# A change to a kernel

A Trainium2 kernel in raw Bass. Each change is traced through the code before it is run; then its result is given, and at the end why.

## The inputs

From the reference program:

~~~python
D_MODEL = 1024
BATCH = 1
SEQ = 256
DEPTH = 4
N_MIXERS = 3
HEAD_DIM = 64
N_HEADS = D_MODEL // HEAD_DIM
MIX_WIDTH = N_HEADS * HEAD_DIM
ROT_DIM = HEAD_DIM // 4
ROPE_THETA = 500000.0
Q_BLOCK = 128
IDX_HEADS = 8
IDX_DIM = 64
IDX_ROT = IDX_DIM // 4
TOPK_MAX = 256
DSA_BLOCK = 32
FOX_HEADS = N_HEADS
MLA_HEADS = N_HEADS
MLA_NOPE = 64
MLA_ROPE = 32
MLA_V = 64
Q_LORA = 384
KV_LORA = 256
D_FF = 2816
ALPHA = (2.0 * DEPTH) ** 0.25
BETA = (8.0 * DEPTH) ** -0.25
LN_EPS = 1e-5
RMS_EPS = 1e-6
N_DSA = (DEPTH + 2) // 3
N_FOX = (DEPTH + 1) // 3
N_MLA = DEPTH // 3
DSA_IN = 3 * MIX_WIDTH + IDX_HEADS * IDX_DIM + IDX_DIM + IDX_HEADS
FOX_IN = 3 * MIX_WIDTH + FOX_HEADS
MLA_IN = Q_LORA + KV_LORA + MLA_ROPE
DEPTH_2 = 1
ATTN_SCALE = HEAD_DIM ** -0.5
SWA_HEADS = 8
SWA_KV_HEADS = 2
SWA_WINDOW = 128
SWA_Q = SWA_HEADS * HEAD_DIM
SWA_KV = SWA_KV_HEADS * HEAD_DIM
SSM_WIDTH = 512
SSM_GROUP = 16
SSM_GROUPS = SSM_WIDTH // SSM_GROUP
SSM_STATE = 64
DT_MIN = 0.001
def setup_inputs(seed=0):
    out = dict(first_inputs(seed))
    for name, value in second_inputs(seed + 1).items():
        if name != "x":
            out[name + "_2"] = value
    return out
def setup_inputs(seed=0):
    import zlib
    import numpy as np
    out = dict(_drawn_inputs(seed))
    spreads = {}
    factors = {'mla_q_norm_g': 8.0,
     'mla_kv_norm_g': 8.0,
     'norm_mix_2': 5.933,
     'sinks_2': 44.072,
     'lam_re_2': 64.0,
     'lam_im_2': 37.856,
     'log_step_2': 39.736,
     'b_re_2': 54.056,
     'b_im_2': 53.712,
     'c_re_2': 54.224,
     'c_im_2': 53.064,
     'norm_ffn_2': 8.699,
     'norm_final_2': 7.992}
    for name, (base, spread) in spreads.items():
        noise = np.random.default_rng([zlib.crc32(name.encode()), seed]).standard_normal(out[name].shape)
        drawn = base * np.exp(spread * noise) if base else spread * noise
        out[name] = __import__('jax').numpy.asarray(drawn.astype(out[name].dtype))
    for name, factor in factors.items():
        out[name] = (out[name] * factor).astype(out[name].dtype)
    return out
~~~

## The kernel

This version passes the check below. Parts that the changes do not touch are left out, as marked.

~~~python
from contextlib import ExitStack
import numpy as np
import concourse.bass as bass
from concourse import mybir
F32 = mybir.dt.float32
F32R = mybir.dt.float32r
ALU = mybir.AluOpType
ACT = mybir.ActivationFunctionType
AX_X = mybir.AxisListType.X
P = 128
S = 256
NT = S // P
DM = 1024
KT = DM // P
DEPTH = 4
NH = 16
DH = 64
DFF = 2816
FIT = DFF // 256
DFF2 = 4096
QL, KVL, RP = 384, 256, 32
MD = DH + RP
# ... lines 23 to 33 left out
FK = DFF2 // 256
# ... lines 35 to 61 left out
NORMED = dict(var_ready=2, rstd_ready=2, nmr_ready=2, xn_act=2, xn_dve=2)
TURNED = dict(t_done=4, xt_dve=4, xt_act=4, xh_ready=4, xl_ready=4, cx_ready=4)
MADE = {
# ... lines 65 to 79 stand in the diff
    "vector": {},
    "scalar": {},
    "gpsimd": dict(rope_done=1),
}
def stages_plan():
# ... lines 85 to 87 left out
        plan.append(dict(kind="ffn", w=0, layer=layer, units=3 * FIT))
        plan.append(dict(kind="norm", g=3 * layer, eps=4 * LN_EPS, c=ALPHA))
# ... lines 90 to 97 left out
        plan.append(dict(kind="attn", mix=mix, layer=layer, j=layer // 3, units=units))
        plan.append(dict(kind="oproj", layer=layer, units=4))
        plan.append(dict(kind="norm", g=3 * layer + 1, eps=LN_EPS, c=2 * ALPHA))
        plan.append(dict(kind="ffn", w=1, layer=layer, units=3 * FIT))
        plan.append(dict(kind="norm", g=3 * layer + 2, eps=4 * LN_EPS,
                         c=2 * ALPHA, bare=layer == DEPTH - 1))
    plan += [
        dict(kind="lift"),
        dict(kind="norm", g=12, eps=RMS_EPS, rms=True),
        dict(kind="attn", mix="col", units=6),
        dict(kind="ssm_in", units=2),
        dict(kind="ssm"),
        dict(kind="glu", units=2),
        dict(kind="branches", units=18),
        dict(kind="oproj2", units=4),
        dict(kind="norm", g=13, eps=RMS_EPS, rms=True, keep=True),
        dict(kind="ff", units=2 * FK),
        dict(kind="final", eps=RMS_EPS, rms=True),
    ]
    unit, base = 0, {name: n for names in CREDITS.values() for name, n in names.items()}
    for n, st in enumerate(plan):
# ... lines 119 to 144 left out
    slot, before, nth, ahead = [], [], [], []
# ... lines 146 to 158 left out
class Chain:
    def __init__(self, eng, sem):
        self.eng, self.sem, self.n = eng, sem, 0
    def link(self, ins):
        ins.then_inc(self.sem, 1)
        self.n += 1
    def wait(self):
        self.eng.wait_ge(self.sem, self.n)
    def step(self, ins):
        self.link(ins)
        self.wait()
def build(nc, a, out, plan, n_units):
    T = tables()
    with ExitStack() as ctx:
# ... lines 173 to 175 left out
        def sem(name):
            if name not in sems:
                sems[name] = ctx.enter_context(nc.semaphore(name))
            return sems[name]
# ... lines 180 to 186 left out
        xh = sb("xh", [P, KT, S], F32R)
        xl = sb("xl", [P, KT, S], F32R)
        cx = sb("cx", [P, KT, S])
        oh = sb("oh", [P, KT, S], F32R)
        ol = sb("ol", [P, KT, S], F32R)
# ... lines 192 to 222 left out
        mhalf = sb("mhalf", [P, 2])
        halfpi = sb("halfpi", [P, 1])
        st6 = sb("st6", [P, NT, 2, 6])
        mv = sb("mv", [P, NT, 2])
        ve = sb("ve", [P, NT, 2])
        rstd = sb("rstd", [P, NT, 2])
# ... lines 229 to 235 left out
        esk = sb("esk", [P, 2, 2])
        cc = sb("cc", [P, 4, 2, 64])
# ... lines 238 to 244 left out
        ps = ctx.enter_context(nc.psum_tensor("ps", [P, 8, 512], F32))
        y = ps[:, 0:4, :].rearrange("p (t n) c -> p t n c", t=NT)
        def tb(st, t, k):
            first = 1 if t and st["next"]["kind"] == "ffn" else 4
# ... lines 249 to 264 left out
        NP = NH // 2
# ... lines 266 to 275 left out
        def pturn_nth(st, i):
            turned = min(i + 2, NP) if st["mix"] == "mla" else min((i + 1) // 2 + 1, NP // 2)
            return turned + i
        def qk_slot(st, i, k=0):
# ... lines 280 to 317 left out
        def split_hi(act, v):
            for u in range(split_to["hi"], min(v + 1, n_units)):
                w = widths[u]
                act.wait_ge(sem(f"loaded{slot[u]}"), 16 * nth[u])
                act.activation(hi(u)[:, 0:w], raw[:, (slot[u] + 1) % SLOTS, 0:w], ACT.Copy).then_inc(sem("hi_ready"), 1)
            split_to["hi"] = max(split_to["hi"], v + 1)
        def split_lo(dve, v):
            for u in range(split_to["lo"], min(v + 1, n_units)):
                w = widths[u]
                dve.wait_ge(sem("hi_ready"), u + 1)
                dve.tensor_tensor(lo(u)[:, 0:w], raw[:, (slot[u] + 1) % SLOTS, 0:w], hi(u)[:, 0:w].bitcast(F32),
                                  ALU.subtract).then_inc(sem("lo_ready"), 1)
            split_to["lo"] = max(split_to["lo"], v + 1)
# ... lines 331 to 408 left out
        slot, before, nth, ahead, sines_u = ring(plan, [src.shape[2] if len(src.shape) == 4 else 1 for src in units])
# ... lines 410 to 417 left out
        def attn_ahead(st, i):
            u, q = st["u"], i // 2
            if st["mix"] == "col":
                last = u + 3 + min(i, 2) if i < 3 else u + 5
            elif st["mix"] == "mla":
                last = u + 3 * q + 4 + i % 2
            else:
                last = unit_of(st, q + 1, 2) if i % 2 == 0 else unit_of(st, q + 2, 1)
            return min(last, st["end"]) + ahead[u]
# ... lines 427 to 436 left out
        def token_major(pe, o, u, c0, n, t, ks, width, k0=0, first=True, final=True, only=None):
            for i, k in enumerate(ks):
                if only is not None and i != only:
                    continue
                c = i * width + c0
                last = mm3(pe, o, xh[:, k0 + k, t * P:(t + 1) * P], xl[:, k0 + k, t * P:(t + 1) * P],
                           hi(u)[:, c:c + n], lo(u)[:, c:c + n], first and i == 0, final and i == len(ks) - 1)
            return last
        def down(pe, u, src, k0, t, c, ns=range(2)):
            for n in ns:
                c0 = c * DM + n * 512
                last = mm3(pe, y[:, t, n, :], src[0][:, k0 + c, t * P:(t + 1) * P], src[1][:, k0 + c, t * P:(t + 1) * P],
                           hi(u)[:, c0:c0 + 512], lo(u)[:, c0:c0 + 512], False, False)
            return last
        def normed(st, t):
            prev = st["prev"]
# ... lines 453 to 455 left out
        def residual(pe, cx_ready, t, ks=range(KT)):
            pe.wait_ge(sem("cx_ready"), cx_ready + 2 * t - 2)
            for k in ks:
                last = pe.matmul(y[:, t, k // 4, (k % 4) * P:(k % 4 + 1) * P],
                                 cx[:, k, t * P:(t + 1) * P], ident[:, :], is_transpose=True,
                                 start=k % 4 == 0, stop=False, skip_group_check=True)
            return last
# ... lines 463 to 467 left out
        def _(sp):
# ... lines 469 to 475 left out
            for n, (dst, name) in enumerate(consts):
                src = nc.inline_tensor(np.ascontiguousarray(T[name]), name=name + "_table").ap()
# ... lines 478 to 506 left out
        def _(pool):
            def rope(buf, off, half, table, A, H, n):
# ... lines 509 to 519 left out
                pool.tensor_tensor(x2, tmp[2], tmp[3], ALU.add).then_inc(sem("rope_done"), 1)
            for name, n in CREDITS["gpsimd"].items():
                pool.sem_inc(sem(name), n)
            pool.memset(ones[:, :], 1.0).then_inc(sem("pool_consts"), 1)
            pool.memset(mhalf[:, :], -0.5).then_inc(sem("pool_consts"), 1)
# ... lines 525 to 537 stand in the diff
                    for t in range(NT):
                        for h in range(2):
                            pool.wait_ge(sem("xt_dve"), b("xt_dve", 0) + 2 * t + h + 1)
                            pool.wait_ge(sem("xt_act"), b("xt_act", 0) + 2 * t + h + 1)
                            pool.tensor_scalar(cx[:, 4 * h:4 * h + 4, t * P:(t + 1) * P], xT[:, 4 * h:4 * h + 4, t * P:(t + 1) * P],
                                               st["c"], 1.0, ALU.mult, ALU.mult).then_inc(sem("cx_ready"), 1)
# ... lines 544 to 552 left out
                if kind == "ffn" and st["u"] == sines_u:
# ... lines 554 to 556 left out
                    A, Bk, C = (v.rearrange("p (j s) -> p j s", j=4) for v in (xn[:, 0, :], xn[:, 1, :], flat[:, 0:1024]))
# ... lines 558 to 571 left out
                if kind == "ssm":
                    pc = Chain(pool, sem("ssm_pool"))
                    for n in range(16):
# ... lines 575 to 584 left out
                        pool.tensor_tensor(h[:, 1, :], pa[:, 1, :], pb[:, 0, :], ALU.add).then_inc(sem("h_made"), 1)
                if kind == "latent":
                    for t in range(NT):
                        pool.wait_ge(sem("la_var"), t + 1)
                        pool.tensor_tensor(rstd[:, t, :], ve[:, t, :], mhalf[:, :], ALU.pow).then_inc(sem("la_rstd"), 1)
# ... lines 590 to 615 left out
        @block.scalar
        def _(act):
# ... lines 618 to 623 stand in the diff
                    act.activation(prm[:, DT, :], prm[:, LS, :], ACT.Exp).then_inc(sem("prm_act"), 1)
                if part == 1:
# ... lines 626 to 628 left out
                    act.activation(prm[:, SI, :], prm[:, PHR, :], ACT.Sin)
                    act.activation(prm[:, T0, :], prm[:, PHR, :], ACT.Abs).then_inc(sem("prm_act"), 1)
# ... lines 631 to 637 stand in the diff
                    act.activation(xn[:, t, 0:512], y[:, t, 0, :], ACT.Identity, bias=nmr[:, t:t + 1],
                                   scale=rstd[:, t, 0:1]).then_inc(sem("xn_act"), 1)
                def turned(t):
# ... lines 641 to 646 stand in the diff
                            if kind == "init":
                                last = act.activation(xT[:, k, tok], tb(st, t, k), ACT.Copy)
                            else:
                                last = act.activation((cx if st.get("bare") else xT)[:, k, tok], tb(st, t, k), ACT.Identity,
                                                      bias=0.0 if "rms" in st else shifts[:, g:g + 1], scale=gains[:, g:g + 1])
                        last.then_inc(sem("xt_act"), 1)
                        if st.get("bare"):
                            continue
                        act.wait_ge(sem("xt_dve"), b("xt_dve", 0) + m + 1)
                        act.wait_ge(sem("xt_act"), b("xt_act", 0) + m + 1)
                        act.activation(xh[:, 4 * h:4 * h + 4, tok], xT[:, 4 * h:4 * h + 4, tok], ACT.Copy).then_inc(sem("xh_ready"), 1)
                    if st.get("keep"):
                        act.wait_ge(sem("xn_dve"), b("xn_dve") + t + 1)
                        act.activation(x2[:, t, :], y[:, t, :, :].rearrange("p n c -> p (n c)"), ACT.Copy).then_inc(sem("kept"), 1)
                if kind == "init":
                    turned(0)
                    split_hi(act, 1)
                    turned(1)
                    split_hi(act, ahead[0] - 1)
# ... lines 666 to 672 stand in the diff
                    if u < n_units:
                        split_hi(act, u + ahead[u] - 1)
                if kind == "final":
                    normal(0)
                    normal(1)
                if kind == "ffn":
# ... lines 679 to 685 stand in the diff
                            if t == 0:
                                act.wait_ge(sem("h0_done"), b("h0_done", 0) + i + 1)
                            else:
                                act.wait_ge(sem("unit_used"), A(i) + 2)
# ... lines 690 to 695 stand in the diff
                        if i >= 2:
                            act.wait_ge(sem("unit_used"), D(i - 2) + 1)
                        c = 2 * (i % 2)
                        act.activation(oh[:, c:c + 2, :], ps[:, 6, :].rearrange("p (c s) -> p c s", c=2), ACT.Copy).then_inc(sem("gh_ready"), 1)
                    split_hi(act, D(FIT - 2) + ahead[u])
# ... lines 701 to 730 left out
                if kind == "latent":
                    split_hi(act, u + 2 + ahead[u])
                    act.wait_ge(sem("la_c"), 5)
                    act.activation(xh[:, 0:5, :], xT[:, 0:5, :], ACT.Copy).then_inc(sem("la_ch"), 1)
                if kind == "attn":
                    mla, col = st["mix"] == "mla", st["mix"] == "col"
                    D = MD if mla else DH
# ... lines 738 to 772 left out
                    def outp(i):
                        act.wait_ge(sem("av_done"), b("av_done", 0) + 2 * i + 2)
                        act.activation(oh[:, i, :], ps[:, 7, 0:S], ACT.Copy).then_inc(sem("oh_ready"), 1)
# ... lines 776 to 796 left out
                    for i in range(NP):
# ... lines 798 to 805 left out
                            if mla or n % 2:
                                turned_qk(n)
# ... lines 808 to 821 stand in the diff
                        act.wait_ge(sem("unit_used"), u + m + 1)
                        act.activation(qk_tm[:, 512 * m:512 * m + 512], ps[:, m, :], ACT.Copy).then_inc(sem("u_moved"), 1)
                        split_hi(act, u + m + ahead[u])
# ... lines 825 to 859 left out
                if kind == "branches":
# ... lines 861 to 868 left out
                    for m in range(4):
# ... lines 870 to 872 left out
                        act.activation(xh[:, 2 * m:2 * m + 2, :], xT[:, 2 * m:2 * m + 2, :], ACT.Copy).then_inc(sem("mix_hi"), 1)
                if kind == "ff":
# ... lines 875 to 877 left out
                    def high(i, j, k0):
# ... lines 879 to 881 left out
                        act.activation(oh[:, 2 * j:2 * j + 2, :], xT[:, 2 * j:2 * j + 2, :], ACT.Copy).then_inc(sem("fh_ready"), 1)
# ... lines 883 to 893 left out
        def _(dve):
# ... lines 895 to 899 left out
            def steps(part):
# ... lines 901 to 927 left out
                if part == 3:
# ... lines 929 to 945 left out
                    for n, (g1, g2, op) in enumerate(((fr, fi, ALU.subtract), (fi, fr, ALU.add))):
                        ch.step(tt(tmp, brr[:, 1], g2, ALU.mult))
# ... lines 948 to 974 stand in the diff
                        for k in (4 * h, 4 * h + 1):
                            g = 8 * st.get("g", 0) + k
                            if kind == "init":
                                last = dve.tensor_copy(xT[:, k, tok], tb(st, t, k))
                            else:
                                last = dve.tensor_scalar((cx if st.get("bare") else xT)[:, k, tok], tb(st, t, k), gains[:, g:g + 1],
# ... lines 981 to 999 stand in the diff
                    turned(1)
                    if u < n_units:
                        split_lo(dve, u + ahead[u] - 1)
# ... lines 1003 to 1008 stand in the diff
                        dve.tensor_tensor(xn[:, t, :], xn[:, t, :], sines[:, 0:DM], ALU.mult).then_inc(sem("out_ready"), 1)
                if kind == "ffn":
# ... lines 1011 to 1022 stand in the diff
                        c = 2 * (i % 2)
                        dve.tensor_tensor(ol[:, c:c + 2, :], ps[:, 6, :].rearrange("p (c s) -> p c s", c=2),
                                          oh[:, c:c + 2, :].bitcast(F32), ALU.subtract).then_inc(sem("gl_ready"), 1)
# ... lines 1026 to 1028 left out
                if kind == "index":
# ... lines 1030 to 1044 left out
                    ch.wait()
# ... lines 1046 to 1056 left out
                    ch.wait()
                    for r in range(TOPK // 8):
                        for t, c0, c1 in ((0, 0, P), (1, P, 3 * P)):
                            ch.link(dve.max(m8[:, t, :], acc[:, c0:c1]))
                        ch.wait()
                        for t, c0, c1 in ((0, 0, P), (1, P, 3 * P)):
                            ch.link(dve.match_replace(acc[:, c0:c1], m8[:, t, :], acc[:, c0:c1], TAKEN))
                        ch.wait()
                    ch.link(dve.tensor_scalar(bias[:, :], acc[:, :], TAKEN, NEG, ALU.not_equal, ALU.mult))
                    ch.wait()
                    ch.link(dve.tensor_tensor(bias[:, :], bias[:, :], causal[:, :], ALU.add))
                    ch.wait()
                if kind == "forget":
# ... lines 1070 to 1073 left out
                    dve.tensor_tensor(zf[:, 0], z, bc(fb[:, :], 1, [P, NT, NH]), ALU.add).then_inc(sem("fg_z"), 1)
# ... lines 1075 to 1077 left out
                    ch.wait()
# ... lines 1079 to 1083 left out
                if kind == "latent":
                    for m in range(3):
                        split_lo(dve, u + m + ahead[u])
                    def var(t):
# ... lines 1088 to 1093 left out
                        ch.wait()
# ... lines 1095 to 1115 left out
                if kind == "attn":
                    mla, col = st["mix"] == "mla", st["mix"] == "col"
                    D = MD if mla else DH
# ... lines 1119 to 1133 left out
                    def front(g):
# ... lines 1135 to 1148 left out
                        else:
                            dve.tensor_scalar(nb[:, h, :], mx[:, h, :], -(D ** -0.5), None, ALU.mult).then_inc(sem("nb_ready"), 1)
# ... lines 1151 to 1161 left out
                    def low(i):
                        dve.wait_ge(sem("oh_ready"), b("oh_ready", 0) + i + 1)
                        dve.tensor_tensor(ol[:, i, :], ps[:, 7, 0:S], oh[:, i, :].bitcast(F32), ALU.subtract).then_inc(sem("ol_ready"), 1)
# ... lines 1165 to 1199 left out
                    for i in range(NP):
# ... lines 1201 to 1205 left out
                                turned_qk(n)
                        if i + 1 < NP:
# ... lines 1208 to 1213 stand in the diff
                            values(1)
# ... lines 1215 to 1222 stand in the diff
                        split_lo(dve, u + m + ahead[u])
                if kind == "ssm":
                    ch.step(dve.memset(flat[:, :], 0.0))
# ... lines 1226 to 1246 left out
                    def ys(q):
# ... lines 1248 to 1250 left out
                        dve.scalar_tensor_tensor(out=ysT[:, q % 2, :], in0=uT[:, q, :], scalar=gains[:, 117 + q:118 + q],
                                                 in1=ps[:, 5 + q % 2, 0:S], op0=ALU.mult, op1=ALU.add).then_inc(sem("ys_made"), 1)
# ... lines 1253 to 1259 left out
                    for n in range(16):
# ... lines 1261 to 1273 left out
                        dve.tensor_tensor_scan(gv[n % 2][:, 1, :], rho, wv[:, 1, :], 0.0, ALU.mult, ALU.add).then_inc(sem("g_scan"), 1)
# ... lines 1275 to 1293 left out
                if kind == "branches":
                    tmp = rt[:, :, :].rearrange("p a c -> p (a c)")
                    for J in range(2):
                        for m in range(3):
                            split_lo(dve, u + 9 * J + m + ahead[u])
                        for g in range(6 * J, 6 * J + 6):
# ... lines 1300 to 1303 left out
                            if m and g:
                                ch.wait()
                            dve.tensor_tensor(mix if m == 0 else tmp, sv, ps[:, 2 * m + jj, :], ALU.mult).then_inc(sem("gate_used"), 1)
                            dve.wait_ge(sem("gate_used"), g + 1)
                            if m:
                                ins = dve.tensor_tensor(mix, mix, tmp, ALU.add)
# ... lines 1310 to 1315 left out
                    for m in range(4):
                        dve.wait_ge(sem("mix_hi"), m + 1)
                        dve.tensor_tensor(xl[:, 2 * m:2 * m + 2, :], xT[:, 2 * m:2 * m + 2, :],
                                          xh[:, 2 * m:2 * m + 2, :].bitcast(F32), ALU.subtract).then_inc(sem("mix_lo"), 1)
                if kind == "ff":
# ... lines 1321 to 1324 left out
                    def low(j, k0):
                        dve.wait_ge(sem("fh_ready"), k0 + 1)
                        dve.tensor_tensor(ol[:, 2 * j:2 * j + 2, :], xT[:, 2 * j:2 * j + 2, :],
                                          oh[:, 2 * j:2 * j + 2, :].bitcast(F32), ALU.subtract).then_inc(sem("fl_ready"), 1)
# ... lines 1329 to 1338 left out
        def _(pe):
            def used(ins):
                ins.then_inc(sem("unit_used"), 1)
# ... lines 1342 to 1344 left out
            def turn_norm(st, t):
                n = st["base"].get
                for h, name in ((0, "xn_act"), (1, "xn_dve")):
                    if st["kind"] == "init":
                        pe.wait_ge(sem("x_loaded"), 48)
                    else:
                        pe.wait_ge(sem(name), n(name, 0) + t + 1)
                    if t:
                        pe.wait_ge(sem("xt_dve"), n("xt_dve", 0) + h + 1)
                        pe.wait_ge(sem("xt_act"), n("xt_act", 0) + h + 1)
# ... lines 1355 to 1360 stand in the diff
                def x_ready(t, h):
# ... lines 1362 to 1370 stand in the diff
                            pe.wait_ge(sem("gl_ready"), b("gl_ready", 0) + i)
                        for c in range(2):
                            for t in range(NT):
                                last = pe.transpose(ps[:, 6, c * S + t * P:c * S + t * P + P], gt[:, t, c * P:(c + 1) * P], ident[:, :])
                        last.then_inc(sem("gt_done"), 1)
# ... lines 1376 to 1403 stand in the diff
                                if m and t == 0:
                                    last.then_inc(sem("h0_done"), 1)
                            used(last)
# ... lines 1407 to 1418 left out
                        for t in range(NT):
                            last = dn(i - 1, t, 1)
                        used(last)
                    e = FIT - 1
                    dn(e - 1, 0, 0)
# ... lines 1424 to 1449 stand in the diff
                    used(last)
                if kind == "forget":
                    for t in range(NT):
# ... lines 1453 to 1463 stand in the diff
                    used(last)
                if kind == "latent":
# ... lines 1466 to 1485 left out
                if kind == "attn":
                    mla, col = st["mix"] == "mla", st["mix"] == "col"
                    D = MD if mla else DH
# ... lines 1489 to 1558 left out
                    def scores(i):
                        for h in range(2):
# ... lines 1561 to 1564 left out
                            A = qkT[0:MD, qk_slot(st, i, h), :] if mla else qkT[DH * h:DH * h + DH, qk_slot(st, i), :]
# ... lines 1566 to 1596 left out
                    def oproj(m, c, t, ns=range(2)):
# ... lines 1598 to 1625 left out
                    else:
                        if st["mix"] == "dsa":
# ... lines 1628 to 1643 left out
                            for h in range(8):
                                t, k = h // 4, h % 4
                                last = token_major(pe, ps[:, t, :], unit_of(st, 0, 1), 0, 512, t, range(4), 512, k0=4, first=False,
                                                   final=True, only=k)
# ... lines 1648 to 1775 left out
                if kind == "oproj":
                    out_n = b("ol_ready")
                    def piece(m, c, t, ns=range(2)):
                        unit_ready(pe, u + m)
                        pe.wait_ge(sem("ol_ready"), out_n - NP + 2 * m + c + 1)
                        return down(pe, u + m, (oh, ol), 2 * m, t, c, ns)
# ... lines 1782 to 1795 stand in the diff
                    pe.wait_ge(sem("mix_lo"), 4)
                    for m in range(2):
                        unit_ready(pe, u + m)
                        for c in range(2):
                            for t in range(NT):
                                last = down(pe, u + m, (xh, xl), 2 * m, t, c)
                        used(last)
                    for t in range(NT):
                        for m in (2, 3):
# ... lines 1805 to 1812 stand in the diff
                                last.then_inc(sem("y0_done"), 1)
                if kind == "lift":
                    turn_norm(prev, 1)
# ... lines 1816 to 1822 stand in the diff
                        unit_ready(pe, u + m)
                        feature_major(pe, ps[:, m, 0:S], u + m, 0, KT, 256)
                        used(feature_major(pe, ps[:, m, S:], u + m, P, KT, 256))
# ... lines 1826 to 1892 left out
                if kind == "ff":
                    def up(j, k0, v):
                        unit_ready(pe, v)
                        if k0 >= 3:
                            pe.wait_ge(sem("relu_done"), k0 - 2)
                        feature_major(pe, ps[:, 4 + j, 0:S], v, 0, KT, 256)
                        used(feature_major(pe, ps[:, 4 + j, S:], v, P, KT, 256))
# ... lines 1900 to 1910 left out
                    for k0 in range(FK - 1):
# ... lines 1912 to 1916 left out
                        for c in range(2):
                            for t in range(NT):
                                last = down(pe, v + 1, (oh, ol), 2 * (k0 % 3), t, c)
                        used(last)
# ... lines 1921 to 1928 stand in the diff
                                last.then_inc(sem("y0_done"), 1)
# ... lines 1930 to 1934 left out
def kernel(**inputs):
# ... lines 1936 to 1946 left out
    plan, n_units = stages_plan()
# ... lines 1948 to 1950 left out
~~~

## The check

Each version is built for the chip and then run in the instruction-level simulator with its race detector on. The run must end, and the outputs must be finite and agree with the reference within bounds. A version can fail by a data race, a semaphore race, a deadlock, NaN or inf, wrong values, a read of memory that it has not written, or a refusal by the build. The simulator fills memory that was never written with NaN and refuses most reads of bytes that still belong to an earlier tile.

## Change 1, to the kernel above

~~~diff
--- before.py
+++ after.py
@@ -65,15 +65,15 @@
     "init": TURNED,
     "norm": NORMED | TURNED,
     "final": NORMED,
-    "ffn": dict(h0_done=FIT, silu_done=2 * FIT, g_made=2 * FIT, gt_done=FIT, gh_ready=FIT, gl_ready=FIT, y0_done=1),
+    "ffn": dict(h0_done=FIT, silu_done=2 * FIT, g_made=2 * FIT, gt_done=FIT, gh_ready=FIT, gl_ready=FIT, y0_done=1, y_half=2),
     "attn": dict(s_filled=NH, masked=NH, nb_ready=NH, exp_done=NH, rs_ready=NH, p_ready=NH,
                  av_done=NH, oh_ready=NH // 2, ol_ready=NH // 2),
     "index": dict(rope_done=2),
     "latent": dict(rope_done=1),
-    "oproj": dict(y0_done=1),
-    "oproj2": dict(y0_done=1),
-    "ff": dict(y0_done=1),
-    "lift": dict(y0_done=2),
+    "oproj": dict(y0_done=1, y_half=2),
+    "oproj2": dict(y0_done=1, y_half=2),
+    "ff": dict(y0_done=1, y_half=2),
+    "lift": dict(y0_done=2, y_half=2),
 }
 CREDITS = {
     "tensor": {},
@@ -525,13 +525,13 @@
             pool.memset(halfpi[:, :], float(np.float32(np.pi / 2))).then_inc(sem("pool_consts"), 1)
             pool.wait_ge(sem("pool_consts"), 3)
             for st in plan:
-                kind, B, u = st["kind"], st["base"], st["u"]
+                kind, B, u, prev = st["kind"], st["base"], st["u"], st["prev"]
                 b = B.get
                 ropes = b("rope_done") - 1
                 if kind in ("norm", "final"):
                     for t in range(NT):
                         pool.wait_ge(sem("var_ready"), b("var_ready", 0) + t + 1)
-                        pool.tensor_tensor(rstd[:, t, 0:1], ve[:, t, 0:1], mhalf[:, 0:1], ALU.pow).then_inc(sem("rstd_ready"), 1)
+                        pool.tensor_scalar(rstd[:, t, 0:1], mv[:, t, 1:2], st["eps"], -0.5, ALU.add, ALU.pow).then_inc(sem("rstd_ready"), 1)
                 if kind == "ffn" and u == 0:
                     pool.wait_ge(sem("consts"), N_CONSTS)
                 if kind in ("norm", "init") and "rms" not in st and not st.get("bare"):
@@ -618,6 +618,7 @@
             for name, n in CREDITS["scalar"].items():
                 act.sem_inc(sem(name), n)
             act.wait_ge(sem("pool_consts"), 3)
+            act.activation(esk[:, 0, :], mhalf[:, :], ACT.Identity)
             def steps(part):
                 if part == 0:
                     act.wait_ge(sem("gains_ready"), 2)
@@ -631,7 +632,7 @@
                     act.wait_ge(sem("prm_act"), 3)
                     act.activation(prm[:, CO, :], prm[:, T0, :], ACT.Sin, scale=-1.0, bias=halfpi[:, :]).then_inc(sem("prm_act"), 1)
             for st in plan:
-                kind, B, u = st["kind"], st["base"], st["u"]
+                kind, B, u, prev = st["kind"], st["base"], st["u"], st["prev"]
                 b = B.get
                 def normal(t):
                     act.wait_ge(sem("nmr_ready"), b("nmr_ready", 0) + t + 1)
@@ -641,6 +642,8 @@
                     tok = slice(t * P, (t + 1) * P)
                     for h in range(2):
                         m = 2 * t + h
+                        if kind == "init" and m == 1:
+                            split_hi(act, 0)
                         act.wait_ge(sem("t_done"), b("t_done", 0) + m + 1)
                         for k in (4 * h + 2, 4 * h + 3):
                             g = 8 * st.get("g", 0) + k
@@ -666,7 +669,7 @@
                 if kind == "norm":
                     normal(0)
                     turned(0)
-                    if u < n_units and ahead[u] == 2:
+                    if u < n_units and (ahead[u] == 2 or prev["kind"] == "oproj"):
                         split_hi(act, u + 1)
                     normal(1)
                     turned(1)
@@ -679,7 +682,8 @@
                     A, D = ffn_units(u)
                     for i in range(FIT):
                         split_hi(act, A(i) + ahead[u])
-                        split_hi(act, A(i) + 1 + ahead[u])
+                        if i:
+                            split_hi(act, A(i) + 1 + ahead[u])
                         if u == 0 and i in (3, 4):
                             steps(i - 3)
                         for t in range(NT):
@@ -690,6 +694,8 @@
                             if i:
                                 act.wait_ge(sem("g_made"), b("g_made", 0) + 2 * i - 1 + t)
                             act.activation(sg[:, t, :], ps[:, 4 + t, 0:256], ACT.Silu).then_inc(sem("silu_done"), 1)
+                        if i == 0:
+                            split_hi(act, A(0) + 1 + ahead[u])
                         if 0 < i < FIT - 1:
                             split_hi(act, D(i - 1) + ahead[u])
                         act.wait_ge(sem("gt_done"), b("gt_done", 0) + i + 1)
@@ -808,14 +814,16 @@
                         if mla and q + 1 < NG:
                             latents(q + 1, 1 + i % 2)
                         turned_p(i)
+                        split_hi(act, attn_ahead(st, i))
                         if i + 1 < NP:
                             exps(2 * i + 2)
                             exps(2 * i + 3)
                         if mla and i % 2 and q + 2 < NG:
                             latents(q + 2, 0)
                         outp(i)
-                        split_hi(act, attn_ahead(st, i))
-                if kind in ("oproj", "oproj2"):
+                if kind == "oproj":
+                    split_hi(act, u + 1 + ahead[u])
+                if kind == "oproj2":
                     split_hi(act, u + 2 + ahead[u])
                 if kind == "ssm_in":
                     for m in range(2):
@@ -948,27 +956,31 @@
                         ch.step(tt(bb[:, n], brr[:, 0], g1, ALU.mult))
                         ch.step(tt(bb[:, n], bb[:, n], tmp, op))
             for st in plan:
-                kind, B, u = st["kind"], st["base"], st["u"]
+                kind, B, u, prev = st["kind"], st["base"], st["u"], st["prev"]
                 b = B.get
+                def first_stats(t):
+                    dve.wait_ge(sem("y_half"), B["y_half"] - 2 + t + 1)
+                    ch.link(dve.bn_stats(st6[:, t, 0, :], y[:, t, 0, :]))
                 def stats(t):
                     name, v = normed(st, t)
                     dve.wait_ge(sem(name), v)
-                    for n in range(2):
-                        ch.link(dve.bn_stats(st6[:, t, n, :], y[:, t, n, :]))
+                    ch.link(dve.bn_stats(st6[:, t, 1, :], y[:, t, 1, :]))
                     ch.wait()
-                    ch.link(dve.bn_aggr(mv[:, t, :], st6[:, t, :, :].rearrange("p a b -> p (a b)")))
-                    ch.wait()
+                    last = dve.bn_aggr(mv[:, t, :], st6[:, t, :, :].rearrange("p a b -> p (a b)"))
                     if "rms" in st:
-                        ch.step(dve.scalar_tensor_tensor(out=mv[:, t, 1:2], in0=mv[:, t, 0:1], scalar=mv[:, t, 0:1],
-                                                         in1=mv[:, t, 1:2], op0=ALU.mult, op1=ALU.add))
-                    dve.tensor_scalar(ve[:, t, 0:1], mv[:, t, 1:2], st["eps"], None, ALU.add).then_inc(sem("var_ready"), 1)
+                        ch.step(last)
+                        last = dve.scalar_tensor_tensor(out=mv[:, t, 1:2], in0=mv[:, t, 0:1], scalar=mv[:, t, 0:1],
+                                                        in1=mv[:, t, 1:2], op0=ALU.mult, op1=ALU.add)
+                        last.then_inc(sem("var_ready"), 1)
+                    if "rms" not in st:
+                        last.then_inc(sem("var_ready"), 1)
                     dve.wait_ge(sem("rstd_ready"), b("rstd_ready", 0) + t + 1)
                     dve.scalar_tensor_tensor(out=nmr[:, t:t + 1], in0=mv[:, t, 0:1], scalar=0.0 if "rms" in st else -1.0,
                                              in1=rstd[:, t, 0:1], op0=ALU.mult, op1=ALU.mult).then_inc(sem("nmr_ready"), 1)
                     dve.wait_ge(sem("nmr_ready"), b("nmr_ready", 0) + t + 1)
                     dve.tensor_scalar(xn[:, t, 512:], y[:, t, 1, :], rstd[:, t, 0:1], nmr[:, t:t + 1],
                                       ALU.mult, ALU.add).then_inc(sem("xn_dve"), 1)
-                def turned(t):
+                def turned(t, between=None):
                     tok = slice(t * P, (t + 1) * P)
                     for h in range(2):
                         dve.wait_ge(sem("t_done"), b("t_done", 0) + 2 * t + h + 1)
@@ -981,19 +993,29 @@
                                                          0.0 if "rms" in st else shifts[:, g:g + 1], ALU.mult, ALU.add)
                         last.then_inc(sem("xt_dve"), 1)
                     if st.get("bare"):
+                        if between:
+                            between()
                         return
                     for h in range(2):
+                        if h and between:
+                            between()
                         dve.wait_ge(sem("xh_ready"), b("xh_ready", 0) + 2 * t + h + 1)
                         dve.tensor_tensor(xl[:, 4 * h:4 * h + 4, tok], xT[:, 4 * h:4 * h + 4, tok],
                                           xh[:, 4 * h:4 * h + 4, tok].bitcast(F32), ALU.subtract).then_inc(sem("xl_ready"), 1)
                 if kind == "init":
-                    turned(0)
+                    turned(0, lambda: split_lo(dve, 0))
                     split_lo(dve, 1)
                     turned(1)
                     split_lo(dve, ahead[0] - 1)
                 if kind == "norm":
+                    first_stats(0)
                     stats(0)
-                    turned(0)
+                    if prev["kind"] == "oproj":
+                        turned(0)
+                        split_lo(dve, u + 1)
+                        first_stats(1)
+                    else:
+                        turned(0, lambda: first_stats(1))
                     stats(1)
                     if u < n_units and ahead[u] == 2:
                         split_lo(dve, u + 1)
@@ -1003,6 +1025,7 @@
                 if kind == "final":
                     dve.wait_ge(sem("gain_in"), 16)
                     for t in range(NT):
+                        first_stats(t)
                         stats(t)
                         dve.wait_ge(sem("xn_act"), b("xn_act") + t + 1)
                         dve.wait_ge(sem("xn_dve"), b("xn_dve") + t + 1)
@@ -1011,12 +1034,15 @@
                     A, D = ffn_units(u)
                     for i in range(FIT):
                         split_lo(dve, A(i) + ahead[u])
-                        split_lo(dve, A(i) + 1 + ahead[u])
+                        if i:
+                            split_lo(dve, A(i) + 1 + ahead[u])
                         for t in range(NT):
                             dve.wait_ge(sem("silu_done"), b("silu_done", 0) + 2 * i + t + 1)
                             if i and t == 0:
                                 dve.wait_ge(sem("gt_done"), b("gt_done", 0) + i)
                             dve.tensor_tensor(gt[:, t, :], sg[:, t, :], ps[:, 4 + t, 256:512], ALU.mult).then_inc(sem("g_made"), 1)
+                        if i == 0:
+                            split_lo(dve, A(0) + 1 + ahead[u])
                         if 0 < i < FIT - 1:
                             split_lo(dve, D(i - 1) + ahead[u])
                         dve.wait_ge(sem("gh_ready"), b("gh_ready", 0) + i + 1)
@@ -1208,6 +1234,7 @@
                             front(2 * i + 2)
                             front(2 * i + 3)
                         turned_p(i)
+                        split_lo(dve, attn_ahead(st, i))
                         if mla and q + 1 < NG:
                             latent_values(q + 1, 1 + i % 2)
                         if col and i == 2:
@@ -1215,8 +1242,9 @@
                         if not mla and not col and i % 2 == 0 and q + 1 < NG:
                             values(q + 1)
                         low(i)
-                        split_lo(dve, attn_ahead(st, i))
-                if kind in ("oproj", "oproj2"):
+                if kind == "oproj":
+                    split_lo(dve, u + 1 + ahead[u])
+                if kind == "oproj2":
                     split_lo(dve, u + 2 + ahead[u])
                 if kind in ("ssm_in", "glu"):
                     for m in range(2):
@@ -1355,6 +1383,13 @@
                     for k in range(4 * h, 4 * h + 4):
                         last = pe.transpose(tb(st, t, k), xn[:, t, k * P:(k + 1) * P], ident[:, :])
                     last.then_inc(sem("t_done"), 1)
+            def by_columns(piece):
+                for c in range(2):
+                    last = piece(c, [0])
+                last.then_inc(sem("y_half"), 1)
+                for c in range(2):
+                    last = piece(c, [1])
+                return last
             for st in plan:
                 kind, B, u, prev = st["kind"], st["base"], st["u"], st["prev"]
                 b = B.get
@@ -1362,9 +1397,9 @@
                     pe.wait_ge(sem("xl_ready"), b("xl_ready") - 3 + 2 * t + h)
                 if kind == "ffn":
                     A, D = ffn_units(u)
-                    def up(i, m, t):
+                    def up(i, m, t, only=None):
                         return token_major(pe, ps[:, 4 + t, :], A(i) + m, 0, 512, t, range(4), 512,
-                                           k0=4 * m, first=m == 0, final=m == 1)
+                                           k0=4 * m, first=m == 0, final=m == 1, only=only)
                     def gturn(i):
                         pe.wait_ge(sem("g_made"), b("g_made", 0) + 2 * i + 2)
                         if i:
@@ -1376,28 +1411,32 @@
                     def dn_ready(i):
                         unit_ready(pe, D(i))
                         pe.wait_ge(sem("gl_ready"), b("gl_ready", 0) + i + 1)
-                    def dn(i, t, c):
-                        return down(pe, D(i), (oh, ol), 2 * (i % 2), t, c)
+                    def dn(i, t, c, ns=range(2)):
+                        return down(pe, D(i), (oh, ol), 2 * (i % 2), t, c, ns)
                     if prev["kind"] == "init":
                         turn_norm(prev, 0)
                     x_ready(0, 0)
                     unit_ready(pe, A(0))
                     up(0, 0, 0)
-                    turn_norm(prev, 1)
                     x_ready(0, 1)
                     unit_ready(pe, A(0) + 1)
-                    up(0, 1, 0).then_inc(sem("h0_done"), 1)
+                    up(0, 1, 0, 0)
+                    turn_norm(prev, 1)
+                    for k in (1, 2, 3):
+                        last = up(0, 1, 0, k)
+                    last.then_inc(sem("h0_done"), 1)
                     pe.wait_ge(sem("xt_dve"), b("xt_dve") - 1)
                     residual(pe, b("cx_ready"), 0)
                     for m in range(2):
                         x_ready(1, m)
                         used(up(0, m, 1))
                     residual(pe, b("cx_ready"), 1)
-                    gturn(0)
                     for i in range(1, FIT):
                         for m in range(2):
                             unit_ready(pe, A(i) + m)
                             for t in range(NT):
+                                if i == 1 and m == 0 and t:
+                                    gturn(0)
                                 if m == 0:
                                     pe.wait_ge(sem("g_made"), b("g_made", 0) + 2 * i - 1 + t)
                                 last = up(i, m, t)
@@ -1424,26 +1463,26 @@
                     gturn(e)
                     dn(e - 1, 0, 1)
                     dn_ready(e)
-                    dn(e, 0, 0)
-                    dn(e, 0, 1).then_inc(sem("y0_done"), 1)
+                    by_columns(lambda c, ns: dn(e, 0, c, ns)).then_inc(sem("y0_done"), 1)
                     dn(e - 1, 1, 0)
                     used(dn(e - 1, 1, 1))
                     turn_norm(st["next"], 0)
-                    dn(e, 1, 0)
-                    used(dn(e, 1, 1))
+                    used(by_columns(lambda c, ns: dn(e, 1, c, ns)))
                 if kind == "index":
                     n = st["j"]
                     for t in range(NT):
                         for m in range(2):
                             x_ready(t, m)
                             unit_ready(pe, u + m)
-                            last = token_major(pe, ps[:, t, :], u + m, 0, 512, t, range(4), 512, k0=4 * m, first=m == 0, final=m == 1)
+                            for k in range(4):
+                                last = token_major(pe, ps[:, t, :], u + m, 0, 512, t, range(4), 512, k0=4 * m, first=m == 0,
+                                                   final=m == 1, only=k)
+                                if t == 0 and m and k == 0:
+                                    turn_norm(prev, 1)
                             if t:
                                 used(last)
                             elif m:
                                 last.then_inc(sem("ix_q"), 1)
-                            else:
-                                turn_norm(prev, 1)
                     unit_ready(pe, u + 2)
                     for t in range(NT):
                         last = token_major(pe, ps[:, 2, t * 72:t * 72 + 72], u + 2, 0, 72, t, range(KT), 72)
@@ -1453,11 +1492,13 @@
                         for m in range(2):
                             x_ready(t, m)
                             unit_ready(pe, u + m)
-                            last = token_major(pe, ps[:, t, :], u + m, 0, 512, t, range(4), 512, k0=4 * m, first=m == 0, final=m == 1)
+                            for k in range(4):
+                                last = token_major(pe, ps[:, t, :], u + m, 0, 512, t, range(4), 512, k0=4 * m, first=m == 0,
+                                                   final=m == 1, only=k)
+                                if t == 0 and m and k == 0:
+                                    turn_norm(prev, 1)
                             if t:
                                 used(last)
-                            elif m == 0:
-                                turn_norm(prev, 1)
                     unit_ready(pe, u + 2)
                     for t in range(NT):
                         last = token_major(pe, ps[:, 3, t * 16:t * 16 + 16], u + 2, 0, 16, t, range(KT), 16)
@@ -1782,14 +1823,12 @@
                     residual(pe, b("cx_ready"), 1, range(4, 8))
                     piece(0, 0, 1, [1])
                     used(piece(0, 1, 1, [1]))
-                    piece(3, 0, 0)
-                    piece(3, 1, 0).then_inc(sem("y0_done"), 1)
+                    by_columns(lambda c, ns: piece(3, c, 0, ns)).then_inc(sem("y0_done"), 1)
                     for m in (1, 2):
                         piece(m, 0, 1, [1])
                         used(piece(m, 1, 1, [1]))
                     turn_norm(st["next"], 0)
-                    piece(3, 0, 1)
-                    used(piece(3, 1, 1))
+                    used(by_columns(lambda c, ns: piece(3, c, 1, ns)))
                 if kind == "oproj2":
                     pe.wait_ge(sem("gate_used"), 12)
                     residuals(pe, b("cx_ready"))
@@ -1805,8 +1844,11 @@
                             unit_ready(pe, u + m)
                             if t and m == 3:
                                 turn_norm(st["next"], 0)
-                            for c in range(2):
-                                last = down(pe, u + m, (xh, xl), 2 * m, t, c)
+                            if m == 2:
+                                for c in range(2):
+                                    last = down(pe, u + m, (xh, xl), 2 * m, t, c)
+                            else:
+                                last = by_columns(lambda c, ns: down(pe, u + m, (xh, xl), 2 * m, t, c, ns))
                             if t:
                                 used(last)
                             elif m == 3:
@@ -1816,7 +1858,8 @@
                     for t in range(NT):
                         pe.wait_ge(sem("xt_dve"), b("xt_dve") + 2 * t - 2)
                         pe.wait_ge(sem("xt_act"), b("xt_act") + 2 * t - 2)
-                        residual(pe, b("cx_ready"), t).then_inc(sem("y0_done"), 1)
+                        residual(pe, b("cx_ready"), t, range(4)).then_inc(sem("y_half"), 1)
+                        residual(pe, b("cx_ready"), t, range(4, 8)).then_inc(sem("y0_done"), 1)
                     turn_norm(st["next"], 0)
                 if kind == "ssm_in":
                     for m in range(2):
@@ -1921,8 +1964,11 @@
                     for t in range(NT):
                         for k0, v in ((FK - 2, u + 2 * FK - 2), (FK - 1, u + 2 * FK - 1)):
                             dn_ready(k0, v)
-                            for c in range(2):
-                                last = down(pe, v, (oh, ol), 2 * (k0 % 3), t, c)
+                            if k0 == FK - 1:
+                                last = by_columns(lambda c, ns: down(pe, v, (oh, ol), 2 * (k0 % 3), t, c, ns))
+                            else:
+                                for c in range(2):
+                                    last = down(pe, v, (oh, ol), 2 * (k0 % 3), t, c)
                             if t:
                                 used(last)
                             elif k0 == FK - 1:
~~~

### Trace

**1. The hunks, in order.**
- Counts: `y_half=2` added to ffn, oproj, oproj2, ff and lift.
- Pool: rstd becomes one `tensor_scalar` on `mv`; `ve` is dropped here.
- ACT: a first `activation` writes `esk[:, 0, :]`. Hi splits move in init, norm, ffn, attn and oproj.
- DVE: `first_stats` reads bank 2t early; `var_ready` moves to `bn_aggr` (rms: the following instruction). Lo splits move likewise.
- PE: `by_columns` signals `y_half`. `turn_norm(prev, 1)` moves into the m=1 product of ffn, index and forget. `gturn(0)` moves into i=1.

**2. Counts of `y_half`.** Norm and final wait for `B["y_half"] - 2 + t + 1`. The first norm follows an ffn, so base is 2 and the waits are 1 and 2. Every printed norm follows ffn, oproj, lift or oproj2, and final follows ff. Each makes two: ffn and oproj call `by_columns` for t=0 and t=1; oproj2 calls it at m=3 and ff at `k0 == FK - 1`, once per t; lift increments per t. The counts agree, and the key exists before its first read.

**3. Is bank 2t final when `y_half` fires?** `by_columns` writes n=0 for c=0,1, increments on the last such matmul, then writes n=1.
- ffn t=0: `dn(e - 1, 0, 0)` and `dn(e - 1, 0, 1)` precede it. For t=1, `used(dn(e - 1, 1, 1))` precedes it.
- oproj t=1: the later pieces for m=1,2 carry `[1]`, so they touch only bank 3.
- oproj2 and ff: only the last unit uses `by_columns`.

The Trainium skill's TensorE page says matmuls complete in program order, so earlier writes are covered. DVE then reads bank 0 while PE writes bank 1, or bank 2 while PE writes bank 3. The PSUM page's collision rule is per bank and quadrant, so these do not meet.

**4. Can `first_stats(1)` hang?** After ffn, PE runs `turn_norm(st["next"], 0)`, needing `xn_act` and `xn_dve` for t=0, then `by_columns` for t=1. DVE finishes `stats(0)` first, then runs `turned(0, lambda: first_stats(1))`. Its t=1 wait comes after both `t_done` waits for t=0, by which time PE is free to go on. Lift posts both halves before its `turn_norm`. There is no cycle.

**5. Statistics chain.** `first_stats` links one `bn_stats`; `stats` links the other and `ch.wait()` waits for the full count, so `bn_aggr` sees both. Without rms, `bn_aggr` carries `var_ready`; Pool reads `mv[:, t, 1:2]` and posts `rstd_ready`, and DVE waits for that before reading `mv`. With rms, `ch.step(last)` closes aggr before the in-place update, which carries `var_ready`. Each path increments once. Is overwriting `st6` safe? The earlier aggr finished before `rstd_ready`, on which DVE waited. `ve` is not read by this pow any more.

**6. Pool operand.** `mv`, `rstd` and both immediates avoid PSUM; the shape is [P,1] on both sides. Pow already ran on Pool as `tensor_tensor`, and Pool `tensor_scalar` with two operations is printed for `cx`. The Trainium skill does not say whether this pair is restricted. The value is the same (var + eps)^-0.5.

**7. `esk`.** `act.wait_ge(sem("pool_consts"), 3)` precedes the read of `mhalf`; source and destination are [P,2]. Later writers of `esk` lie in left-out lines.

**8. Init.** ACT does m=0, then `split_hi(act, 0)`, then m=1. DVE posts both `xt_dve`, does xl for h=0 after `xh_ready` 1, then `split_lo(dve, 0)` after hi 0. ACT reaches hi 0 without needing that lo. It then splits unit 1 before `turned(1)`, so PE's earlier need of unit 1 is met.

**9. ffn head.** PE now needs `x_ready(0, 1)` and unit u+1 before `turn_norm(prev, 1)`. The xl for t=0, h=1 is made in `turned(0)`, before `stats(1)`. Is u+1 split by then? After oproj, norm splits u+1 before its t=1 work on both engines; with `ahead[u] == 2` otherwise, ACT does so too, while DVE splits it after `stats(1)` and before `turned(1)`. With ahead 3 after an ffn, `D(FIT - 2) + 3` should reach the next u+1, given D(9)=u+31. A stage change from ahead 2 to 3 would break this, and `ring` is left out. Bank 4 was already open across `turn_norm(prev, 1)`, through m=0; the single extra k adds no new bank. `only=0`, then 1, 2, 3 gives four products with `final` at i=3.

**10. `gturn(0)`.** At i=1, m=0, `up(1, 0, 0)` needs unit u+2, split at the start of i=0 at the latest, and `g_made` 1, which means silu and product have left bank 4. Then `gturn(0)` waits for `g_made` 2 and fills bank 6; `up(1, 0, 1)` follows. ACT reaches its `gt_done` wait after splitting u+1+ahead, whose load waits for no unit of this ffn. DVE makes both g before that split. No cycle appears.

**11. index and forget.** t=0 accumulates in bank 0; `turn_norm(prev, 1)` comes after m=1, k=0. For these followers `first` is 4, clear of bank 0. In forget's hunk the `o` bank is `ps[:, t, :]` as well. Need of u+1 closes as in step 9, with the same reservation.

**12. oproj.** Splitting stops at u+1+ahead. At ahead 3 that is u+4, possibly waiting for unit u+1, released before `turn_norm(st["next"], 0)` and independent of statistics. The u+5 split moves to norm after `turned(0)` and may need u+2, also released by then. At ahead 2 the target u+3 is still reached.

**13. attn.** `split_hi(act, attn_ahead(st, i))` now precedes `exps(2 * i + 2)` and `outp(i)`; `split_lo` precedes `values(q + 1)` and `low(i)`. Could loading wait for a unit that PE releases only after one of those? PE's loop and the loader are left out, so this stays open. The split target is unchanged.

**14. lift.** Residual blocks 0–3 start bank 2t at k=0 and 4–7 start bank 2t+1 at k=4, with one increment each. The repeated `cx_ready` wait is harmless.

**15. Weighing.** No printed line yields a race, a bad value or an illegal shape. The riskiest new access is `first_stats(1)` on bank 2, closed by `last.then_inc(sem("y_half"), 1)` after the n=0 matmuls. The residual risk is a deadlock through the moved splits in attn or a mixed `ahead`. The forecast is a pass.

Verdict before the run: it passes the check (chance of passing: 75 in 100).

### Result

The version was refused by the build.

~~~text
AssertionError: tensor_scalar on nc.gpsimd: op0=add and op1=pow must each be one of bypass, add, subtract, mult, max, min, is_equal, is_gt, is_ge, is_le, is_lt, the Pool engine's TENSOR_SCALAR op set (neuron-cc: NCC_IXCG966 "Instruction engine check failed (Pool)"; a bit-vector op pair is a Vector-engine-only form there, NCC_IBIR766). not_equal and the bit-vector ops run on nc.vector.tensor_scalar; divide, pow, mod and abs_max on neither engine's tensor_scalar
  line 1994, in kernel: build(nc, args, out, plan, n_units)
  line 506, in build: @block.gpsimd
  line 534, in _: pool.tensor_scalar(rstd[:, t, 0:1], mv[:, t, 1:2], st["eps"], -0.5, ALU.add, ALU.pow).then_inc(sem("rstd_ready"), 1)
~~~

## Trying a fix

The build refuses line 534 of the kernel: a Pool `tensor_scalar` may take only the listed operations, and `ALU.pow` is not among them; `ALU.add` is. Change 1 set this off by folding the epsilon add and the power into one instruction. Step 6 of the trace inferred the pair from a Pool `tensor_tensor` with pow and a two-operation `tensor_scalar`, but neither shows this pair is allowed. A repair needs var + eps in memory, then the old `tensor_tensor` pow with `mhalf`. The add stays on Pool, writing `ve`, so `var_ready` can remain on `bn_aggr` or the rms update. Pow reads what the add wrote, so Pool must wait for the add; a `Chain` on its own semaphore counts that. The printed latent pow is already a `tensor_tensor`; no other printed Pool line has the slip.

~~~diff
--- before.py
+++ after.py
@@ -525,4 +525,5 @@
             pool.memset(halfpi[:, :], float(np.float32(np.pi / 2))).then_inc(sem("pool_consts"), 1)
             pool.wait_ge(sem("pool_consts"), 3)
+            eps_chain = Chain(pool, sem("eps_added"))
             for st in plan:
                 kind, B, u, prev = st["kind"], st["base"], st["u"], st["prev"]
@@ -532,5 +533,6 @@
                     for t in range(NT):
                         pool.wait_ge(sem("var_ready"), b("var_ready", 0) + t + 1)
-                        pool.tensor_scalar(rstd[:, t, 0:1], mv[:, t, 1:2], st["eps"], -0.5, ALU.add, ALU.pow).then_inc(sem("rstd_ready"), 1)
+                        eps_chain.step(pool.tensor_scalar(ve[:, t, 0:1], mv[:, t, 1:2], st["eps"], 1.0, ALU.add, ALU.mult))
+                        pool.tensor_tensor(rstd[:, t, 0:1], ve[:, t, 0:1], mhalf[:, 0:1], ALU.pow).then_inc(sem("rstd_ready"), 1)
                 if kind == "ffn" and u == 0:
                     pool.wait_ge(sem("consts"), N_CONSTS)
~~~

Add and mult are both in the permitted set, multiplying by 1.0 changes nothing, and the pow is the form that passed before. `rstd_ready` still follows the read of `mv`, so its next write and the reuse of `ve` stay ordered. One semaphore is added, with one increment per add. The larger risk is a fault the refusal hid: a deadlock in the moved attn splits, or a race around `esk`, both resting on left-out lines. Chance of passing: 72 in 100.

The patched version passed the check.

The pass confirms that the refusal is cured and that no second fault lay behind it in this check; the patched version was not run on a chip. The change's shorter Vector chain is kept. What is given up is the single Pool instruction: an add, a wait on `eps_added` and a pow take its place, with one more semaphore. No run tested the patch without that wait, so its need is not proven. The lines that write `ve` for the latent pow are left out, so that the reuse of `ve` is ordered there rests on the pass and not on printed code.

## Why change 1 failed

The case turns on the Pool engine's own list of operations for `tensor_scalar`, which the message gives. Values, waits and shapes play no part, since the assertion names only the pair op0=add and op1=pow. Before the change these lines were protected because the exponent came from `mhalf`, a tile that `pool.memset(mhalf[:, :], -0.5)` fills, through a `tensor_tensor`. Moving the refused line to `nc.vector` would not help (not run): the message rules out pow there too.

The trace in hindsight. Step 6 went wrong. It reached the right line, saw that "Pow already ran on Pool as `tensor_tensor`" and that a two-operation `tensor_scalar` stands for `cx`, and joined the two into legality. The `cx` line uses `ALU.mult, ALU.mult`, and the printed pows on Pool are both `tensor_tensor` against `mhalf`. A tile filled with the constant -0.5, where an immediate would be simpler, was the printed sign that the form might not exist. The step left the pair open, then closed on equal values, and step 15 wrote that no printed line yields "an illegal shape" without weighing the open operation.

Step 9 takes D(9)=u+31 as given while the body of `ffn_units` is not printed; the number is an inference, which fits the 3 * FIT = 33 units and the printed order of the `used` calls, where D(9) and D(10) come last. The other steps concern order, counts, banks and shapes, on which this refusal does not bear. The patched version keeps the `y_half` and split changes and the new `esk` line, and it passed, so the residual deadlock of steps 13 and 15 did not occur in that run.

To carry over. When a change moves an ALU operation into another instruction form on an engine, check that operation for that form and that engine; pow in Pool's `tensor_tensor` says nothing of pow in its `tensor_scalar`.
